# A change to a kernel

A Trainium2 kernel in Tile. Each change is traced through the code before it is run; then its result is given, and at the end why.

## The inputs

From the reference program:

~~~python
D_MODEL = 1024
BATCH = 1
SEQ = 4096
DEPTH = 1
CHUNK = 64
Q_BLOCK = 128
FOX_HEADS = 8
FOX_HEAD_DIM = 64
FOX_WIDTH = FOX_HEADS * FOX_HEAD_DIM
RET_HEADS = 4
RET_HEAD_DIM = 128
RET_WIDTH = RET_HEADS * RET_HEAD_DIM
D_MIX = FOX_WIDTH + RET_WIDTH
SPLIT_SIZES = [FOX_WIDTH, FOX_WIDTH, FOX_WIDTH, FOX_WIDTH, FOX_HEADS, RET_WIDTH, RET_WIDTH, RET_WIDTH, RET_WIDTH]
D_IN = sum(SPLIT_SIZES)
ROPE_BASE = 10000.0
NORM_EPS = 1e-6
GN_EPS = 1e-5
kernel_name = "hybrid_fox_retention_block"
_drawn_inputs = setup_inputs
def setup_inputs(seed: int = 0) -> dict:
    key = jax.random.key(seed)
    kx, kg1, kin, kfb, kout, kg2 = jax.random.split(key, 6)
    x = jax.random.normal(kx, (BATCH, SEQ, D_MODEL), jnp.float32)
    pre_norm_gain = 1.0 + 0.02 * jax.random.normal(kg1, (DEPTH, D_MODEL), jnp.float32)
    w_in = jax.random.normal(kin, (DEPTH, D_MODEL, D_IN), jnp.float32) * (D_MODEL ** -0.5)
    fox_forget_bias = jnp.linspace(1.0, 6.0, FOX_HEADS, dtype=jnp.float32)[None, :] + 0.01 * jax.random.normal(kfb, (DEPTH, FOX_HEADS), jnp.float32)
    w_out = jax.random.normal(kout, (DEPTH, D_MIX, D_MODEL), jnp.float32) * (D_MIX ** -0.5)
    post_norm_gain = 1.0 + 0.02 * jax.random.normal(kg2, (DEPTH, D_MODEL), jnp.float32)
    return {"x": x, "pre_norm_gain": pre_norm_gain, "w_in": w_in, "fox_forget_bias": fox_forget_bias, "w_out": w_out, "post_norm_gain": post_norm_gain}
def setup_inputs(seed=0):
    import zlib
    import numpy as np
    out = dict(_drawn_inputs(seed))
    spreads = {}
    factors = {}
    for name, (base, spread) in spreads.items():
        noise = np.random.default_rng([zlib.crc32(name.encode()), seed]).standard_normal(out[name].shape)
        drawn = base * np.exp(spread * noise) if base else spread * noise
        out[name] = __import__('jax').numpy.asarray(drawn.astype(out[name].dtype))
    for name, factor in factors.items():
        out[name] = (out[name] * factor).astype(out[name].dtype)
    return out
~~~

## The kernel

This version passes the check below.

~~~python
import math
from contextlib import ExitStack
import concourse.bass as bass
import concourse.tile as tile
from concourse import mybir
from concourse._compat import with_exitstack
F32 = mybir.dt.float32
F32R = mybir.dt.float32r
F16 = mybir.dt.float16
BF16 = mybir.dt.bfloat16
AF = mybir.ActivationFunctionType
ALU = mybir.AluOpType
AX = mybir.AxisListType
D = 1024
KT = 8
FH = 8
RH = 4
NEG = -1.0e30
NORM_EPS = 1e-6
GN_EPS = 1e-5
PSHIFT = 24.0
PASSES = ((0, 0), (0, 1), (1, 0))
COST_MM = 216.0
PLO_POOL = (1,)
@with_exitstack
def kernel_body(
    ctx: ExitStack,
    tc: tile.TileContext,
    x: bass.AP,
    pre_gain: bass.AP,
    w_in: bass.AP,
    fbias: bass.AP,
    w_out: bass.AP,
    post_gain: bass.AP,
    rope: bass.AP,
    cst: bass.AP,
    chunk_decay,
    out: bass.AP,
):
    nc = tc.nc
    S = x.shape[1]
    NT = S // 128
    NB = S // 512
    x2 = x[0]
    w2 = w_in[0]
    wo2 = w_out[0]
    out2 = out[0]
    KC = max(8, NB + 1)
    BUFS = dict(w=8, xt=8, kc=KC, vt=KC, s4=5, xq=4, lq=2, s2=9, z1=5, pf=2, ph=5, pl=5, sm=13, cc=2, st=2, mx=2, pv=2, gen=2)
    sbp = ctx.enter_context(tc.tile_pool(name="sbp", bufs=1))
    psp = ctx.enter_context(tc.tile_pool(name="psp", bufs=1, space=bass.MemoryType.PSUM))
    drp = ctx.enter_context(tc.tile_pool(name="drp", bufs=1, space=bass.MemoryType.DRAM))
    cnt = [0]
    def SB(tag, shape, dt=F32):
        cnt[0] += 1
        return sbp.tile(shape, dt, tag=tag, name=f"{tag}_{cnt[0]}", bufs=BUFS.get(tag, 1))
    def PS(tag):
        cnt[0] += 1
        return psp.tile([128, 512], F32, tag=tag, name=f"{tag}_{cnt[0]}", bufs=BUFS[tag])
    def DR(name, shape, dt=F32):
        return drp.tile(shape, dt, tag=name, name=name)
    def f32(ap):
        return ap.bitcast(F32)
    def mm(o, lhsT, rhs, start, stop):
        nc.tensor.matmul(out=o, lhsT=lhsT, rhs=rhs, start=start, stop=stop, skip_group_check=True)
    def dma(o, i):
        nc.sync.dma_start(out=o, in_=i)
    chains = []
    def spawn(gen):
        if next(gen, None) is not None:
            chains.append(gen)
    def tick():
        for c in list(chains):
            if next(c, None) is None:
                chains.remove(c)
    def flush():
        while chains:
            tick()
    def tt(o, a, b, op):
        nc.vector.tensor_tensor(out=o, in0=a, in1=b, op=op)
    def ts(o, a, s1, s2, op0, op1):
        nc.vector.tensor_scalar(out=o, in0=a, scalar1=s1, scalar2=s2, op0=op0, op1=op1)
    def stt(o, a, s, b, op0, op1):
        nc.vector.scalar_tensor_tensor(out=o, in0=a, scalar=s, in1=b, op0=op0, op1=op1)
    XT = DR("XT", [NB, KT, 128, 2, 512])
    QL = [DR(f"QL{h}", [2, 64, S]) for h in range(FH)]
    KL = [DR(f"KL{h}", [2, 64, S]) for h in range(FH)]
    CK = DR("CK", [3, FH, S])
    ZO = DR("ZO", [3, 512])
    VD = [DR(f"VD{g}", [4, 128, NT, 129], F16) for g in range(2)]
    ZD = [DR(f"ZD{g}", [4, 128, NT, 64]) for g in range(2)]
    MX = [DR(f"MX{b}", [KT, 128, 4, 128]) for b in range(NB)]
    NC1 = 256 + RH * 128 + 2 * RH
    csb = SB("csb", [128, NC1])
    tri = csb[:, 0:128]
    idf = csb[:, 128:256]
    dpt = csb[:, 256 : 256 + RH * 128].rearrange("p (h i) -> p h i", h=RH)
    kdec = csb[:, 256 + RH * 128 : 256 + RH * 128 + RH]
    epsp = csb[:, 256 + RH * 128 + RH : NC1]
    idb = SB("idb", [128, 128], BF16)
    maskT = SB("maskT", [128, 128], BF16)
    maskM = SB("maskM", [128, 128], BF16)
    gain = SB("gain", [128, KT])
    fbb = SB("fbb", [128, FH])
    wff = SB("wff", [128, KT, FH])
    nhalf = SB("nhalf", [128, 4])
    onesr = SB("onesr", [1, 128])
    vsc = [SB(f"vsc{g}", [128, 2]) for g in range(2)]
    state = [SB(f"state{h}", [128, 5, 128]) for h in range(2)]
    def setup():
        dma(gain, pre_gain[0].rearrange("(k p) -> p k", p=128))
        dma(csb, cst[:, 0:NC1])
    def setup2():
        dma(wff, w2[:, 2048 : 2048 + FH].rearrange("(k p) e -> p k e", p=128))
        dma(fbb, fbias[0:1, :].to_broadcast([128, FH]))
        nc.vector.memset(nhalf, -0.5)
        nc.vector.memset(onesr, 1.0)
        mk = SB("s2", [128, 2, 128])
        dma(mk, cst[:, NC1 : NC1 + 256].rearrange("p (a i) -> p a i", a=2))
        zo = SB("s2", [3, 512])
        nc.vector.memset(zo, 1.0)
        nc.vector.memset(zo[0:1], 0.0)
        dma(ZO, zo)
        on = SB("s2", [FH, 512])
        nc.vector.memset(on, 1.0)
        for b in range(NB):
            dma(CK[0, :, b * 512 : (b + 1) * 512], on)
        nc.vector.tensor_copy(out=idb, in_=idf)
        nc.vector.tensor_copy(out=maskT, in_=mk[:, 0, :])
        nc.vector.tensor_copy(out=maskM, in_=mk[:, 1, :])
    def w_raw(g, k):
        raw = SB("s4" if g else "kc", [128, 4, 256])
        if g < 4:
            base = 0 if g < 2 else 2048 + FH
            src = w2[k * 128 : (k + 1) * 128, base : base + 2048].rearrange("p (s c) -> p s c", s=4)
            dma(raw, src[:, :, (g % 2) * 256 : (g % 2) * 256 + 256])
        else:
            dma(raw, wo2[k * 128 : (k + 1) * 128, :].rearrange("p (s c) -> p s c", s=4))
        return raw
    def w_split(g, k, raw):
        wt = SB("w", [128, 2, 1024 + FH], F32R)
        r = raw.rearrange("p s c -> p (s c)")
        if g == 4:
            nc.scalar.copy(out=wt[:, 0, 0:1024], in_=r)
            tt(wt[:, 1, 0:1024], r, f32(wt[:, 0, 0:1024]), ALU.subtract)
            return wt
        if g == 0:
            parts = [(r[:, 0:768], 0, 768), (wff[:, k, :], 768, 776), (r[:, 768:1024], 776, 1032)]
        else:
            parts = [(r, 0, 1024)]
        gk = gain[:, k : k + 1]
        for src, a, b in parts:
            nc.scalar.activation(out=wt[:, 0, a:b], in_=src, func=AF.Copy, scale=gk)
            stt(wt[:, 1, a:b], src, gk, f32(wt[:, 0, a:b]), ALU.mult, ALU.subtract)
        return wt
    def v_scale(g, W):
        mk = SB("sm", [128, KT])
        for k in range(KT):
            nc.vector.tensor_reduce(out=mk[:, k : k + 1], in_=f32(W[k][:, 0, 512:768]), axis=AX.X, op=ALU.max, apply_absolute_value=True)
        m1 = SB("sm", [128, 1])
        nc.vector.tensor_reduce(out=m1, in_=mk, axis=AX.X, op=ALU.max)
        p = PS("gen")
        nc.tensor.transpose(p[0:1, 0:128], m1, idf)
        m2 = SB("sm", [1, 1])
        nc.vector.tensor_reduce(out=m2, in_=p[0:1, 0:128], axis=AX.X, op=ALU.max)
        ts(m2, m2, 1e-30, 1.0 / 32.0, ALU.max, ALU.mult)
        p2 = PS("gen")
        mm(p2[:, 0:1], onesr, m2, True, True)
        nc.vector.tensor_copy(out=vsc[g][:, 1:2], in_=p2[:, 0:1])
        nc.vector.reciprocal(out=vsc[g][:, 0:1], in_=vsc[g][:, 1:2])
        ts(vsc[g][:, 0:1], vsc[g][:, 0:1], 0.5, None, ALU.mult, ALU.bypass)
    def a_load(b, i):
        xs = []
        for t in (2 * i, 2 * i + 1):
            xt_ = SB("s4", [128, D])
            dma(xt_, x2[b * 512 + t * 128 : b * 512 + (t + 1) * 128, :])
            xs.append(xt_)
        return xs
    def ptt(o, a, b, op):
        nc.gpsimd.tensor_tensor(out=o, in0=a, in1=b, op=op)
    def rstd_of(ss, n, scale, eps):
        v, r, a = (SB("sm", [128, 4])[:, 0:n] for _ in range(3))
        nc.gpsimd.tensor_scalar(out=v, in0=ss[:, 0:n], scalar1=scale, scalar2=eps, op0=ALU.mult, op1=ALU.add)
        ptt(r, v, nhalf[:, 0:n], ALU.pow)
        ptt(a, r, r, ALU.mult)
        ptt(a, a, v, ALU.mult)
        nc.gpsimd.tensor_scalar(out=a, in0=a, scalar1=-0.5, scalar2=1.5, op0=ALU.mult, op1=ALU.add)
        ptt(r, r, a, ALU.mult)
        return r
    def a_norm(xs):
        ss = SB("sm", [128, 4])
        for t in range(2):
            junk = SB("s2", [128, D], BF16)
            nc.scalar.activation(out=junk, in_=xs[t], func=AF.Square, accum_out=ss[:, t : t + 1])
            yield 1
        r = rstd_of(ss, 2, 1.0 / D, NORM_EPS)
        yield 1
        yield 1
        for t in range(2):
            ts(xs[t], xs[t], r[:, t : t + 1], None, ALU.mult, ALU.bypass)
            yield 1
    def split_bank(p, o):
        nc.scalar.copy(out=o[:, 0, :], in_=p)
        tt(o[:, 1, :], p, f32(o[:, 0, :]), ALU.subtract)
    def a_k(b, xs, i, k, X):
        if i == 0:
            X.append(SB("xt" if b % 2 == 0 else "kc", [128, 2, 512], F32R))
        o = X[k]
        p = PS("gen")
        for t in range(2):
            nc.tensor.transpose(p[:, t * 128 : (t + 1) * 128], xs[t][:, k * 128 : (k + 1) * 128], idf)
        sl = slice(i * 256, i * 256 + 256)
        nc.scalar.copy(out=o[:, 0, sl], in_=p[:, 0:256])
        yield 1
        tt(o[:, 1, sl], p[:, 0:256], f32(o[:, 0, sl]), ALU.subtract)
        if i == 1:
            for _ in range(3):
                yield 1
            dma(XT[b, k], f32(o))
    def xt_load(b, k):
        o = SB("xt", [128, 2, 512], F32R)
        dma(f32(o), XT[b, k])
        return o
    def unit(outs, lhs, rhss):
        for k in range(KT):
            for i, (pw, px) in enumerate(PASSES):
                for o, r in zip(outs, rhss):
                    mm(o, lhs(k, pw, px), r(k, pw, px), k == 0 and i == 0, k == KT - 1 and i == 2)
            yield k
    def unit_T(W, X, col, p):
        return unit([p], lambda k, pw, px: W[k][:, pw, col : col + 128], [lambda k, pw, px: X[k][:, px, :]])
    def unit_N(W, X, t, cols, ps):
        return unit(
            ps,
            lambda k, pw, px: X[k][:, px, t * 128 : (t + 1) * 128],
            [lambda k, pw, px, c=c: W[k][:, pw, c[0] : c[1]] for c in cols],
        )
    def evac_qk(p, g, b, j):
        ih = 1 if j < 2 else 0
        if g == 0:
            hi, lo = SB("xq", [128, 512], F32R), SB("lq", [128, 512], F32R)
        else:
            st = SB("s4", [128, 2, 512], F32R)
            hi, lo = st[:, ih, :], st[:, 1 - ih, :]
        nc.scalar.copy(out=hi, in_=p)
        yield 1
        tt(lo, p, f32(hi), ALU.subtract)
        for _ in range(3):
            yield 1
        dst = QL if j < 2 else KL
        sl = slice(b * 512, (b + 1) * 512)
        for a in range(2):
            h = 4 * g + 2 * (j % 2) + a
            ps = slice(a * 64, (a + 1) * 64)
            if g == 0:
                dma(dst[h][ih, :, sl], f32(hi[ps]))
                dma(dst[h][1 - ih, :, sl], f32(lo[ps]))
            else:
                dma(dst[h][:, :, sl].rearrange("w p t -> p w t"), f32(st[ps]))
    def fox_stage():
        vst = SB("s4", [128, 4, 4, 129], F16)
        nc.gpsimd.memset(vst[:, :, :, 64:65], 1.0)
        return vst, [None]
    def evac_vz(pv_, pz, g, b, t, vst, zst, pf_=None, ff=None):
        if t % 2 == 0:
            zst[0] = SB("s2", [128, 4, 2, 64])
        zs = zst[0]
        f = vsc[g][:, 0:1]
        pvh = pv_.rearrange("p (h d) -> p h d", h=4)
        nc.scalar.activation(out=vst[:, :, t, 0:64], in_=pvh, func=AF.Copy, scale=f)
        th = SB("z1", [128, 256])
        nc.scalar.activation(out=th, in_=pz, func=AF.Tanh, scale=0.5)
        if pf_ is not None:
            tt(ff[:, t, :], pf_, fbb, ALU.add)
        yield 1
        stt(vst[:, :, t, 65:129], pvh, f, vst[:, :, t, 0:64], ALU.mult, ALU.subtract)
        stt(zs[:, :, t % 2, :], th.rearrange("p (h d) -> p h d", h=4), 1.0, pz.rearrange("p (h d) -> p h d", h=4), ALU.add, ALU.mult)
        for _ in range(3):
            yield 1
        if t % 2:
            dma(ZD[g][:, :, 4 * b + t - 1 : 4 * b + t + 1, :].rearrange("h p t d -> p h (t d)"), zs.rearrange("p h t d -> p h (t d)"))
        if t == 3:
            dma(VD[g][:, :, 4 * b : 4 * b + 4, :].rearrange("h p t d -> p h (t d)"), vst.rearrange("p h t d -> p h (t d)"))
    def forget_block(b, ff):
        n = 4 * FH
        f = ff.rearrange("p t h -> p (t h)")
        a = SB("sm", [128, n])
        e = SB("sm", [128, n])
        y = SB("sm", [128, n])
        q = SB("sm", [128, n])
        y2 = SB("sm", [128, n])
        yield 1
        yield 1
        stt(a, f, -1.0, f, ALU.mult, ALU.min)
        yield 1
        nc.scalar.activation(out=e, in_=a, func=AF.Exp)
        yield 1
        ts(y, e, 2.0, None, ALU.add, ALU.bypass)
        yield 1
        nc.vector.reciprocal(out=y, in_=y)
        yield 1
        tt(y, y, e, ALU.mult)
        yield 1
        tt(y2, y, y, ALU.mult)
        yield 1
        ts(q, y2, 1.0 / 17.0, None, ALU.mult, ALU.bypass)
        for c in (15.0, 13.0, 11.0, 9.0, 7.0, 5.0, 3.0):
            yield 1
            stt(q, q, 1.0 / c, y2, ALU.add, ALU.mult)
        yield 1
        stt(q, q, 1.0, y, ALU.add, ALU.mult)
        ts(a, f, 0.0, None, ALU.min, ALU.bypass)
        yield 1
        lf = SB("sm", [128, 4, FH])
        stt(lf.rearrange("p t h -> p (t h)"), q, -2.0, a, ALU.mult, ALU.add)
        yield 1
        yield 1
        p = PS("gen")
        for t in range(4):
            mm(p[0:FH, t * 128 : (t + 1) * 128], lf[:, t, :], tri, t == 0, t == 3)
        yield 1
        c = SB("s2", [FH, 512])
        carry = carries[-1]
        for t in range(4):
            sl = slice(t * 128, (t + 1) * 128)
            if t == 0 and carry is None:
                nc.vector.tensor_copy(out=c[:, sl], in_=p[0:FH, sl])
            else:
                prev = carry[:, 511:512] if t == 0 else c[:, t * 128 - 1 : t * 128]
                ts(c[:, sl], p[0:FH, sl], prev, None, ALU.add, ALU.bypass)
            yield 1
        carries.append(c)
        hi, lo = SB("xq", [FH, 512], F32R), SB("lq", [FH, 512], F32R)
        nc.scalar.activation(out=hi, in_=c, func=AF.Copy, scale=-8.0)
        yield 1
        stt(lo, c, -8.0, f32(hi), ALU.mult, ALU.subtract)
        for _ in range(3):
            yield 1
        dma(CK[1, :, b * 512 : (b + 1) * 512], f32(hi))
        dma(CK[2, :, b * 512 : (b + 1) * 512], f32(lo))
    carries = [None]
    def phase_f0():
        setup()
        xa = a_load(0, 0)
        raws = [w_raw(0, 0)]
        xb = a_load(0, 1)
        raws.append(w_raw(0, 1))
        setup2()
        spawn(a_norm(xa))
        flush()
        W = []
        X = []
        for k in range(KT):
            W.append(w_split(0, k, raws[k]))
            if k + 2 < KT:
                raws.append(w_raw(0, k + 2))
            spawn(a_k(0, xa, 0, k, X))
            tick()
        spawn(a_norm(xb))
        flush()
        for k in range(KT):
            spawn(a_k(0, xb, 1, k, X))
            tick()
        v_scale(0, W)
        for b in range(NB):
            more = b + 1 < NB
            nX = []
            todo = []
            if more:
                xa = a_load(b + 1, 0)
                xb = a_load(b + 1, 1)
                todo = [(xa, 0, k) for k in range(KT)] + [(xb, 1, k) for k in range(KT)]
            ff = SB("sm", [128, 4, FH])
            ticks = [0]
            def f0_tick(last_k=None):
                ticks[0] += 1
                n = ticks[0]
                tick()
                if more:
                    if n == 9:
                        spawn(a_norm(xa))
                    if n == 18:
                        spawn(a_norm(xb))
                    if n >= 28 and n % 2 == 0 and todo:
                        xs, i, k = todo.pop(0)
                        spawn(a_k(b + 1, xs, i, k, nX))
            for j in range(4):
                p = PS("st")
                for k in unit_T(W, X, j * 128, p):
                    f0_tick()
                spawn(evac_qk(p, 0, b, j))
            vst, zst = fox_stage()
            for t in range(4):
                pa = PS("mx")
                pb = PS("pv")
                last = not more and t == 3
                for k in unit_N(W, X, t, ((512, 776), (776, 1032)), [pa[:, 0:264], pb[:, 0:256]]):
                    f0_tick()
                    if last:
                        f1.pre(k)
                spawn(evac_vz(pa[:, 0:256], pb[:, 0:256], 0, b, t, vst, zst, pa[:, 256:264], ff))
            assert not todo
            spawn(forget_block(b, ff))
            X = nX
        flush()
    class Group:
        def __init__(self, g):
            self.g = g
            self.W, self.X, self.raws = [], [], []
            self.done = 0
        def pre(self, k):
            self.raws.append(w_raw(self.g, k))
            if k >= 1:
                self.W.append(w_split(self.g, k - 1, self.raws[k - 1]))
            if self.g < 4:
                self.X.append(xt_load(0, k))
        def finish_pre(self):
            for k in (KT - 1,):
                self.W.append(w_split(self.g, k, self.raws[k]))
    f1, r0, r1, og = Group(1), Group(2), Group(3), Group(4)
    nxt_group = {1: r0, 2: r1, 3: og}
    def group_blocks(G):
        X = G.X
        for b in range(NB):
            nX = []
            def hook(k, b=b, nX=nX):
                if b + 1 < NB:
                    nX.append(xt_load(b + 1, k))
                else:
                    nxt_group[G.g].pre(k)
            yield b, X, hook
            G.done = b + 1
            X = nX
    def fill_f1():
        G = f1
        G.finish_pre()
        W = G.W
        yield 10000.0
        v_scale(1, W)
        for b, X, hook in group_blocks(G):
            for j in range(4):
                p = PS("gen")
                for k in unit_T(W, X, j * 128, p):
                    yield 3 * COST_MM
                spawn(evac_qk(p, 1, b, j))
            vst, zst = fox_stage()
            for t in range(4):
                p = PS("gen")
                for k in unit_N(W, X, t, ((512, 1024),), [p]):
                    if t == 3:
                        hook(k)
                    yield 3 * COST_MM
                spawn(evac_vz(p[:, 0:256], p[:, 256:512], 1, b, t, vst, zst))
    def rope_evac(p, rp, o):
        t2 = SB("s2", [128, 512])
        tt(o, p, rp[:, 0, :], ALU.mult)
        yield 1
        tt(t2[0:64], p[64:128], rp[0:64, 1, :], ALU.mult)
        yield 1
        tt(t2[64:128], p[0:64], rp[64:128, 1, :], ALU.mult)
        yield 1
        tt(o, o, t2, ALU.add)
    def group_norm(o, b, h, zz):
        o3 = o.rearrange("p (c i) -> p c i", c=4)
        mv = SB("sm", [128, 4, 2])
        bs = SB("sm", [128, 4, 6])
        yield 1
        for c in range(4):
            nc.vector.bn_stats(out=bs[:, c, :], in_=o3[:, c, :])
            if c % 2:
                yield 1
        for c in range(4):
            nc.vector.bn_aggr(out=mv[:, c, :], in_=bs[:, c, :])
        yield 1
        r = rstd_of(mv[:, :, 1], 4, 1.0, epsp[:, h : h + 1])
        for _ in range(3):
            yield 1
        for c in range(4):
            ts(o3[:, c, :], o3[:, c, :], mv[:, c, 0:1], r[:, c : c + 1], ALU.subtract, ALU.mult)
            if c % 2:
                yield 1
        stt(o3, o3, 0.5, zz, ALU.mult, ALU.mult)
        yield 1
        yield 1
        dma(MX[b][4 + h], o3)
    def retention(b, g, hh, qT, kT, vt, zt):
        h = 2 * (g - 2) + hh
        cd = chunk_decay[h]
        cs = [slice(c * 128, (c + 1) * 128) for c in range(4)]
        vh = slice(hh * 128, (hh + 1) * 128)
        pt = PS("gen")
        for c in range(4):
            nc.tensor.transpose(pt[:, cs[c]], kT[:, cs[c]], idf)
        yield 4 * 109
        kd = SB("s2", [128, 512])
        nc.scalar.activation(out=kd, in_=pt, func=AF.Copy, scale=kdec[:, h : h + 1])
        yield 0
        psc = PS("gen")
        for c in range(4):
            mm(psc[:, cs[c]], kT[:, cs[c]], qT[:, cs[c]], c == 0, c == 3)
        yield 4 * 218
        sT = SB("s2", [128, 512])
        tt(
            sT.rearrange("p (c i) -> p c i", c=4),
            psc.rearrange("p (c i) -> p c i", c=4),
            dpt[:, h : h + 1, :].to_broadcast([128, 4, 128]),
            ALU.mult,
        )
        yield 0
        pu = PS("gen")
        for c in range(4):
            mm(pu[:, cs[c]], kd[:, cs[c]], vt[:, c, vh], c == 0, c == 3)
        yield 4 * 218
        sa = state[hh]
        sl5 = [(4 * b + c) % 5 for c in range(5)]
        if b == 0:
            nc.vector.memset(sa[:, 0, :], 0.0)
        for c in range(4):
            stt(sa[:, sl5[c + 1], :], sa[:, sl5[c], :], cd, pu[:, cs[c]], ALU.mult, ALU.add)
        yield 0
        po = PS("gen")
        for c in range(4):
            mm(po[:, cs[c]], sT[:, cs[c]], vt[:, c, vh], c == 0, False)
            mm(po[:, cs[c]], qT[:, cs[c]], sa[:, sl5[c], :], False, c == 3)
        yield 8 * 218
        o = SB("s2", [128, 512])
        nc.scalar.copy(out=o, in_=po)
        spawn(group_norm(o, b, h, zt[:, :, vh]))
        yield 0
    def evac_r(p, t, vt, zt):
        nc.scalar.copy(out=vt[:, t, :], in_=p[:, 0:256])
        th = SB("z1", [128, 256])
        nc.scalar.activation(out=th, in_=p[:, 256:512], func=AF.Tanh, scale=0.5)
        yield 1
        stt(zt[:, t, :], th, 1.0, p[:, 256:512], ALU.add, ALU.mult)
    def fill_r(G):
        g = G.g
        G.finish_pre()
        W = G.W
        yield 10000.0
        rets = []
        def pump(k):
            if k not in (3, 4, 6, 7):
                return 0
            while rets:
                c = next(rets[0], None)
                if c is not None:
                    return c
                rets.pop(0)
            return 0
        for b, X, hook in group_blocks(G):
            vt = SB("s4", [128, 4, 256])
            zt = SB("s4", [128, 4, 256])
            for t in range(4):
                p = PS("gen")
                for k in unit_N(W, X, t, ((512, 1024),), [p]):
                    yield 3 * COST_MM + pump(k)
                spawn(evac_r(p, t, vt, zt))
                if t == 2:
                    rp = SB("s4", [128, 2, 512])
                    dma(rp, rope[b])
            for hh in range(2):
                qk = []
                for j in (hh, 2 + hh):
                    p = PS("gen")
                    for k in unit_T(W, X, j * 128, p):
                        if j == 3:
                            hook(k)
                        yield 3 * COST_MM + pump(k)
                    o = SB("s2", [128, 512])
                    spawn(rope_evac(p, rp, o))
                    qk.append(o)
                rets.append(retention(b, g, hh, qk[0], qk[1], vt, zt))
        for _ in range(3):
            yield 1000.0
        while rets:
            yield 1000.0 + pump(3)
    items = [(h, qb) for h in range(FH) for qb in range(NB)]
    attn_done = {}
    chunks = {}
    chunk_list = [(h, c) for h in range(FH) for c in range(NB)]
    need_f1 = [lambda n: None]
    def load_chunk(h, c):
        if h >= 4:
            need_f1[0](c + 1)
        kc = SB("kc", [128, 2, 512], F32R)
        sl = slice(c * 512, (c + 1) * 512)
        dma(f32(kc[:, 0, :]), KL[h].rearrange("w p t -> (w p) t")[:, sl])
        dma(f32(kc[0:3, 1, :]), CK[:, h, sl])
        dma(f32(kc[3:67, 1, :]), KL[h][0, :, sl])
        vt = SB("vt", [128, 4, 129], F16)
        dma(vt, VD[h // 4][h % 4, :, 4 * c : 4 * c + 4, :])
        chunks[h, c] = (kc, vt)
    xqs = {}
    lqs = {}
    def load_x(n):
        if n >= len(items):
            return
        h, qb = items[n]
        if h >= 4:
            need_f1[0](qb + 1)
        xq = SB("xq", [128, 512], F32R)
        sl = slice(qb * 512, (qb + 1) * 512)
        dma(f32(xq[0:3, :]), ZO)
        dma(f32(xq[3:67, :]), QL[h][1, :, sl])
        xqs[n] = xq
    def load_lq(n):
        if n >= len(items):
            return
        h, qb = items[n]
        lq = SB("lq", [128, 512], F32R)
        dma(f32(lq), QL[h].rearrange("w p t -> (w p) t")[:, qb * 512 : (qb + 1) * 512])
        z = SB("z1", [128, 4, 64])
        dma(z, ZD[h // 4][h % 4, :, 4 * qb : 4 * qb + 4, :])
        lqs[n] = (lq, z)
    def max_tiles(n):
        if n >= len(items):
            return
        h, qb = items[n]
        xq = xqs[n]
        mrow = SB("mrow", [128, 4, NB])
        for t in range(4):
            for c in range(qb + 1):
                kc, _ = chunks[h, c]
                diag = c == qb
                w = 128 * (t + 1) if diag else 512
                wm = max(w, 256)
                p = PS("mx")
                mm(p[:, 0:wm], xq[0:67, t * 128 : (t + 1) * 128], kc[0:67, 1, 0:wm], True, not diag)
                if diag:
                    mm(p[:, w - 128 : w], idb, maskM, False, True)
                nc.vector.tensor_reduce(out=mrow[:, t, c : c + 1], in_=p[:, 0:w], axis=AX.X, op=ALU.max)
                yield 1
        spawn(max_row(xq, mrow, qb))
    def max_row(xq, mrow, qb):
        m4 = SB("sm", [128, 4])
        nc.vector.tensor_reduce(out=m4, in_=mrow[:, :, 0 : qb + 1], axis=AX.X, op=ALU.max, negate=True)
        yield 1
        p = PS("mx")
        for t in range(4):
            nc.tensor.transpose(p[0:1, t * 128 : (t + 1) * 128], m4[:, t : t + 1], idf)
        yield 1
        ts(xq[0:1, :], p[0:1, :], PSHIFT, None, ALU.add, ALU.bypass)
    def drain(gen):
        for _ in gen:
            pass
    def attention():
        for i in range(min(len(chunk_list), BUFS["kc"])):
            load_chunk(*chunk_list[i])
        cpos = [BUFS["kc"]]
        for n in range(4):
            load_x(n)
        for n in range(2):
            load_lq(n)
        drain(max_tiles(0))
        drain(max_tiles(1))
        flush()
        pvq = []
        LAG = 3
        def plo(kt):
            return nc.gpsimd.tensor_tensor if PLO_POOL[kt % len(PLO_POOL)] else nc.vector.tensor_tensor
        def emit_pv():
            it, kt, i, ph, pl, first, last = pvq.pop(0)
            h, qb = items[it["n"]]
            _, vt = chunks_use[it["n"], kt]
            if first:
                it["acc"] = [PS("pv"), PS("pv")]
            for t in range(max(0, i), 4):
                a = it["acc"][t // 2]
                o = (t % 2) * 256
                sl = slice(t * 128, (t + 1) * 128)
                v = vt[:, kt % 4, :]
                mm(a[:, o : o + 129], ph[:, sl], v, first and t % 2 == 0, False)
                mm(a[:, o : o + 65], pl[:, sl], v[:, 0:65], False, i == t)
            if qb == NB - 1 and kt % 4 == 3 and cpos[0] < len(chunk_list):
                load_chunk(*chunk_list[cpos[0]])
                cpos[0] += 1
            if i == 1 or last:
                b = 0 if i == 1 else 1
                if b == 0:
                    it["ac"] = SB("s2", [128, 4, 129])
                nc.scalar.copy(
                    out=it["ac"][:, 2 * b : 2 * b + 2, :],
                    in_=it["acc"][b].rearrange("p (t d) -> p t d", t=2)[:, :, 0:129],
                )
            if last:
                spawn(finish_item(it))
        def finish_item(it):
            h, qb = items[it["n"]]
            ac = it["ac"]
            z = it["z"]
            rec = SB("sm", [128, 4, 1])
            o = ac[:, :, 0:64]
            yield 1
            nc.vector.reciprocal(out=rec, in_=ac[:, :, 64:65])
            tt(o, o, ac[:, :, 65:129], ALU.add)
            yield 1
            ts(rec, rec, vsc[h // 4][:, 1:2], None, ALU.mult, ALU.bypass)
            tt(o, o, z, ALU.mult)
            yield 1
            tt(o, o, rec.to_broadcast([128, 4, 64]), ALU.mult)
            for _ in range(3):
                yield 1
            dma(MX[qb][h // 2][:, :, (h % 2) * 64 : (h % 2) * 64 + 64], o)
            attn_done[h, qb] = True
        chunks_use = {}
        for n, (h, qb) in enumerate(items):
            xq = xqs.pop(n)
            lq, z = lqs.pop(n)
            it = dict(n=n, z=z)
            mg = max_tiles(n + 2)
            nm = 4 * (items[n + 2][1] + 1) + 1 if n + 2 < len(items) else 0
            steps = 4 * (qb + 1)
            em = 0
            for kt in range(steps):
                c, kk = kt // 4, kt % 4
                kc, vt = chunks[h, c]
                chunks_use[n, kt] = (kc, vt)
                i = kt - 4 * qb
                q0 = max(0, i) * 128
                qm = min(q0, 256)
                st = PS("st")
                mm(st[:, qm:512], kc[0:67, 1, kk * 128 : (kk + 1) * 128], xq[0:67, qm:512], True, False)
                mm(st[:, qm:512], kc[:, 0, kk * 128 : (kk + 1) * 128], lq[:, qm:512], False, i < 0)
                if i >= 0:
                    mm(st[:, q0 : q0 + 128], idb, maskT, False, True)
                pf = SB("pf", [128, 512])
                ph = SB("ph", [128, 512], F16)
                pl = SB("pl", [128, 512], F16)
                nc.scalar.activation(out=pf[:, q0:512], in_=st[:, q0:512], func=AF.Exp, scale=0.125)
                nc.scalar.activation(out=ph[:, q0:512], in_=st[:, q0:512], func=AF.Exp, scale=0.125)
                plo(kt)(out=pl[:, q0:512], in0=pf[:, q0:512], in1=ph[:, q0:512], op=ALU.subtract)
                pvq.append((it, kt, i, ph, pl, kt == 0, kt == steps - 1))
                tgt = (nm * (kt + 1)) // steps
                while em < tgt:
                    em += 1
                    next(mg, None)
                if len(pvq) > LAG:
                    emit_pv()
                yield 1000.0 * (512 - q0) / 512
            drain(mg)
            load_x(n + 4)
            load_lq(n + 2)
        while pvq:
            emit_pv()
    def fill_o():
        G = og
        G.finish_pre()
        W = G.W
        gb = SB("s4", [128, D])
        dma(gb, post_gain[0:1, :].to_broadcast([128, D]))
        yield 10000.0
        banks = [0]
        def bank():
            banks[0] += 1
            return PS("gen" if attn_alive[0] else ("gen", "st", "mx")[banks[0] % 3])
        def prep(n):
            b, t = n // 4, n % 4
            mxt = SB("s4", [128, KT, 128])
            dma(mxt, MX[b][:, :, t, :].rearrange("e p d -> p e d"))
            X = []
            yield 0
            for half in range(2):
                p = bank()
                for e in range(4):
                    nc.tensor.transpose(p[:, e * 128 : (e + 1) * 128], mxt[:, half * 4 + e, :], idf)
                o = SB("xt", [128, 2, 512], F32R)
                split_bank(p, o)
                X += [o[:, :, e * 128 : (e + 1) * 128] for e in range(4)]
                yield 440
            Xs[n] = X
        def o_half(p, y, ss, hf, gb):
            junk = SB("s2", [128, 512], BF16)
            nc.scalar.activation(out=junk, in_=p, func=AF.Square, accum_out=ss[:, hf : hf + 1])
            tt(y[:, hf * 512 : (hf + 1) * 512], p, gb[:, hf * 512 : (hf + 1) * 512], ALU.mult)
            yield 1
        def o_final(y, ss, xr, r0_):
            yield 1
            ptt(ss[:, 2:3], ss[:, 0:1], ss[:, 1:2], ALU.add)
            r = rstd_of(ss[:, 2:3], 1, 1.0 / D, NORM_EPS)
            for _ in range(3):
                yield 1
            stt(y, y, r[:, 0:1], xr, ALU.mult, ALU.add)
            yield 1
            dma(out2[r0_ : r0_ + 128, :], y)
        Xs = {}
        for n in range(NT):
            b, t = n // 4, n % 4
            if n == 0 or (n not in preps):
                preps[n] = None
                while not all((h, b) in attn_done for h in range(FH)):
                    yield -1
                flush()
                yield from prep(n)
            r0_ = n * 128
            tag = "s4" if attn_alive[0] else "kc"
            xr = SB(tag, [128, D])
            dma(xr, x2[r0_ : r0_ + 128, :])
            y = SB(tag, [128, D])
            ss = SB("sm", [128, 4])
            X = Xs.pop(n)
            nxt = None
            for hf in range(2):
                p = bank()
                if n + 1 < NT and nxt is None and all((h, (n + 1) // 4) in attn_done for h in range(FH)):
                    flush()
                    preps[n + 1] = nxt = prep(n + 1)
                    next(nxt)
                for k in unit(
                    [p],
                    lambda k, pw, px: X[k][:, px, :],
                    [lambda k, pw, px: W[k][:, pw, hf * 512 : (hf + 1) * 512]],
                ):
                    yield 3 * COST_MM
                    if hf == 1 and nxt is not None and k in (1, 4):
                        yield next(nxt)
                spawn(o_half(p, y, ss, hf, gb))
            if nxt is not None:
                for c in nxt:
                    yield c
            spawn(o_final(y, ss, xr, r0_))
        flush()
    preps = {}
    attn_alive = [True]
    def fillers():
        yield from fill_f1()
        yield from fill_r(r0)
        yield from fill_r(r1)
        yield from fill_o()
    with tc.manual_schedule():
        phase_f0()
        fg = fillers()
        alive = [True]
        def step_fill():
            try:
                tick()
                return next(fg)
            except StopIteration:
                alive[0] = False
                return -1
        def need(n):
            while f1.done < n and alive[0]:
                step_fill()
            flush()
        need_f1[0] = need
        RATIO = 1.18
        credit = 0.0
        for c in attention():
            tick()
            credit = min(credit + c * RATIO, 4000.0)
            while credit > 0 and alive[0]:
                u = step_fill()
                if u < 0:
                    break
                credit -= u
        attn_alive[0] = False
        flush()
        while alive[0]:
            if step_fill() < 0 and alive[0]:
                raise RuntimeError("the filler is blocked")
def _constants(S):
    import numpy as np
    half = 64
    f = np.float32
    inv = (f(1.0) / (f(10000.0) ** (np.arange(half, dtype=f) / f(half)))).astype(f)
    ang = (np.arange(S, dtype=f)[:, None] * inv[None, :]).astype(f)
    cos = np.cos(ang.astype(np.float64)).astype(f).T
    sin = np.sin(ang.astype(np.float64)).astype(f).T
    tab = np.stack([np.concatenate([cos, cos], 0), np.concatenate([-sin, sin], 0)], 0)
    rope = np.ascontiguousarray(tab.reshape(2, 128, S // 512, 512).transpose(2, 1, 0, 3))
    lg = np.log1p(-np.exp(np.linspace(math.log(1.0 / 32), math.log(1.0 / 512), RH)))
    dk = 128.0 ** -0.5
    i = np.arange(128)
    ii, jj = i[None, :], i[:, None]
    tri = (jj <= ii).astype(f)
    mT = np.where(jj > ii, f(NEG), f(0.0)).astype(f)
    parts = [tri, np.eye(128, dtype=f)]
    for h in range(RH):
        same = (ii // 64) == (jj // 64)
        earlier = (jj // 64) < (ii // 64)
        dist = np.where(same, np.abs(ii - jj), ii - jj)
        d = np.where(same | earlier, np.exp(lg[h] * dist), 0.0)
        parts.append((d * np.exp(-lg[h] * (ii + 1.0)) * dk).astype(f))
    parts.append(np.stack([np.exp(lg[h] * (127.0 - i)) * dk for h in range(RH)], 1).astype(f))
    parts.append(np.stack([GN_EPS * np.exp(-2.0 * lg[h] * (i + 1.0)) for h in range(RH)], 1).astype(f))
    parts += [mT, np.ascontiguousarray(mT.T)]
    cst = np.ascontiguousarray(np.concatenate(parts, 1))
    return rope, cst, [float(np.exp(lg[h] * 128.0)) for h in range(RH)]
_INS = ["x", "pre_norm_gain", "w_in", "fox_forget_bias", "w_out", "post_norm_gain"]
def kernel(**inputs):
    import numpy as _np
    import concourse.bacc as _bacc
    import concourse.tile as _tile
    from concourse import mybir as _mybir
    from concourse.bass_utils import run_bass_kernel_spmd as _run
    nc = _bacc.Bacc("TRN2", target_bir_lowering=False, num_devices=1, dynamic_dma_scratch_size=1024)
    arrays, args = {}, []
    shape = inputs["x"].shape
    rope, cst, decay = _constants(shape[1])
    named = [(n, inputs[n]) for n in _INS] + [("rope", rope), ("cst", cst)]
    for name, a in named:
        a = _np.ascontiguousarray(a)
        arrays[f"in_{name}_dram"] = a
        args.append(nc.dram_tensor(f"in_{name}_dram", a.shape, _mybir.dt.from_np(a.dtype), kind="ExternalInput").ap())
    out = nc.dram_tensor("out_0_dram", shape, _mybir.dt.from_np(_np.dtype("float32")), kind="ExternalOutput").ap()
    with _tile.TileContext(nc) as tc:
        kernel_body(tc, *args, decay, out)
    r = _run(nc, [arrays], core_ids=[0])
    return r.results[0]["out_0_dram"]
~~~

## The check

Each version is built for the chip and then run in the instruction-level simulator with its race detector on. The run must end, and the outputs must be finite and agree with the reference within bounds. A version can fail by a data race, a semaphore race, a deadlock, NaN or inf, wrong values, a read of memory that it has not written, or a refusal by the build. The simulator fills memory that was never written with NaN and refuses most reads of bytes that still belong to an earlier tile. Tile gives a tile its slot at its first write; tiles of one tag take their slots in the order in which the code first writes them, while other ready work may be reordered; a deadlock over slots is found when the kernel is built.

## Change 1, to the kernel above

~~~diff
--- before.py
+++ after.py
@@ -102,7 +102,6 @@
     maskM = SB("maskM", [128, 128], BF16)
     gain = SB("gain", [128, KT])
     fbb = SB("fbb", [128, FH])
-    wff = SB("wff", [128, KT, FH])
     nhalf = SB("nhalf", [128, 4])
     onesr = SB("onesr", [1, 128])
     vsc = [SB(f"vsc{g}", [128, 2]) for g in range(2)]
@@ -111,7 +110,6 @@
         dma(gain, pre_gain[0].rearrange("(k p) -> p k", p=128))
         dma(csb, cst[:, 0:NC1])
     def setup2():
-        dma(wff, w2[:, 2048 : 2048 + FH].rearrange("(k p) e -> p k e", p=128))
         dma(fbb, fbias[0:1, :].to_broadcast([128, FH]))
         nc.vector.memset(nhalf, -0.5)
         nc.vector.memset(onesr, 1.0)
@@ -129,50 +127,59 @@
         nc.vector.tensor_copy(out=maskT, in_=mk[:, 0, :])
         nc.vector.tensor_copy(out=maskM, in_=mk[:, 1, :])
     def w_raw(g, k):
-        raw = SB("s4" if g else "kc", [128, 4, 256])
-        if g < 4:
-            base = 0 if g < 2 else 2048 + FH
-            src = w2[k * 128 : (k + 1) * 128, base : base + 2048].rearrange("p (s c) -> p s c", s=4)
-            dma(raw, src[:, :, (g % 2) * 256 : (g % 2) * 256 + 256])
+        rows = slice(k * 128, (k + 1) * 128)
+        raw = SB("s4", [128, 1024 + (FH if g == 0 else 0)])
+        if g == 4:
+            dma(raw, wo2[rows, :])
+            return raw
+        base = 0 if g < 2 else 2048 + FH
+        src = w2[rows, base : base + 2048].rearrange("p (s c) -> p s c", s=4)[:, :, (g % 2) * 256 : (g % 2) * 256 + 256]
+        if g == 0:
+            dma(raw[:, 0:768].rearrange("p (s c) -> p s c", s=3), src[:, 0:3])
+            dma(raw[:, 768:776], w2[rows, 2048 : 2048 + FH])
+            dma(raw[:, 776:1032], src[:, 3])
         else:
-            dma(raw, wo2[k * 128 : (k + 1) * 128, :].rearrange("p (s c) -> p s c", s=4))
+            dma(raw.rearrange("p (s c) -> p s c", s=4), src)
         return raw
     def w_split(g, k, raw):
         wt = SB("w", [128, 2, 1024 + FH], F32R)
-        r = raw.rearrange("p s c -> p (s c)")
+        n = raw.shape[1]
+        hi, lo = wt[:, 0, 0:n], wt[:, 1, 0:n]
         if g == 4:
-            nc.scalar.copy(out=wt[:, 0, 0:1024], in_=r)
-            tt(wt[:, 1, 0:1024], r, f32(wt[:, 0, 0:1024]), ALU.subtract)
-            return wt
-        if g == 0:
-            parts = [(r[:, 0:768], 0, 768), (wff[:, k, :], 768, 776), (r[:, 768:1024], 776, 1032)]
+            nc.scalar.copy(out=hi, in_=raw)
+            tt(lo, raw, f32(hi), ALU.subtract)
         else:
-            parts = [(r, 0, 1024)]
-        gk = gain[:, k : k + 1]
-        for src, a, b in parts:
-            nc.scalar.activation(out=wt[:, 0, a:b], in_=src, func=AF.Copy, scale=gk)
-            stt(wt[:, 1, a:b], src, gk, f32(wt[:, 0, a:b]), ALU.mult, ALU.subtract)
+            gk = gain[:, k : k + 1]
+            nc.scalar.activation(out=hi, in_=raw, func=AF.Copy, scale=gk)
+            stt(lo, raw, gk, f32(hi), ALU.mult, ALU.subtract)
         return wt
     def v_scale(g, W):
         mk = SB("sm", [128, KT])
         for k in range(KT):
             nc.vector.tensor_reduce(out=mk[:, k : k + 1], in_=f32(W[k][:, 0, 512:768]), axis=AX.X, op=ALU.max, apply_absolute_value=True)
+            if k + 1 < KT:
+                yield 1
         m1 = SB("sm", [128, 1])
         nc.vector.tensor_reduce(out=m1, in_=mk, axis=AX.X, op=ALU.max)
+        yield 1
         p = PS("gen")
         nc.tensor.transpose(p[0:1, 0:128], m1, idf)
         m2 = SB("sm", [1, 1])
         nc.vector.tensor_reduce(out=m2, in_=p[0:1, 0:128], axis=AX.X, op=ALU.max)
+        yield 1
         ts(m2, m2, 1e-30, 1.0 / 32.0, ALU.max, ALU.mult)
+        yield 1
         p2 = PS("gen")
         mm(p2[:, 0:1], onesr, m2, True, True)
+        yield 1
         nc.vector.tensor_copy(out=vsc[g][:, 1:2], in_=p2[:, 0:1])
-        nc.vector.reciprocal(out=vsc[g][:, 0:1], in_=vsc[g][:, 1:2])
+        nc.vector.reciprocal(out=vsc[g][:, 0:1], in_=p2[:, 0:1])
+        yield 1
         ts(vsc[g][:, 0:1], vsc[g][:, 0:1], 0.5, None, ALU.mult, ALU.bypass)
-    def a_load(b, i):
+    def a_load(b, n0, n1, tag="s4"):
         xs = []
-        for t in (2 * i, 2 * i + 1):
-            xt_ = SB("s4", [128, D])
+        for t in range(n0, n1):
+            xt_ = SB(tag, [128, D])
             dma(xt_, x2[b * 512 + t * 128 : b * 512 + (t + 1) * 128, :])
             xs.append(xt_)
         return xs
@@ -188,32 +195,34 @@
         ptt(r, r, a, ALU.mult)
         return r
     def a_norm(xs):
+        n = len(xs)
         ss = SB("sm", [128, 4])
-        for t in range(2):
+        for t in range(n):
             junk = SB("s2", [128, D], BF16)
             nc.scalar.activation(out=junk, in_=xs[t], func=AF.Square, accum_out=ss[:, t : t + 1])
             yield 1
-        r = rstd_of(ss, 2, 1.0 / D, NORM_EPS)
-        yield 1
-        yield 1
-        for t in range(2):
+        r = rstd_of(ss, n, 1.0 / D, NORM_EPS)
+        yield 1
+        yield 1
+        for t in range(n):
             ts(xs[t], xs[t], r[:, t : t + 1], None, ALU.mult, ALU.bypass)
             yield 1
     def split_bank(p, o):
         nc.scalar.copy(out=o[:, 0, :], in_=p)
         tt(o[:, 1, :], p, f32(o[:, 0, :]), ALU.subtract)
-    def a_k(b, xs, i, k, X):
-        if i == 0:
-            X.append(SB("xt" if b % 2 == 0 else "kc", [128, 2, 512], F32R))
+    def a_k(b, xs, t0, k, X):
+        if t0 == 0:
+            X.append(SB("kc" if b % 2 == 0 else "xt", [128, 2, 512], F32R))
         o = X[k]
+        n = len(xs)
         p = PS("gen")
-        for t in range(2):
+        for t in range(n):
             nc.tensor.transpose(p[:, t * 128 : (t + 1) * 128], xs[t][:, k * 128 : (k + 1) * 128], idf)
-        sl = slice(i * 256, i * 256 + 256)
-        nc.scalar.copy(out=o[:, 0, sl], in_=p[:, 0:256])
-        yield 1
-        tt(o[:, 1, sl], p[:, 0:256], f32(o[:, 0, sl]), ALU.subtract)
-        if i == 1:
+        sl = slice(t0 * 128, (t0 + n) * 128)
+        nc.scalar.copy(out=o[:, 0, sl], in_=p[:, 0 : n * 128])
+        yield 1
+        tt(o[:, 1, sl], p[:, 0 : n * 128], f32(o[:, 0, sl]), ALU.subtract)
+        if t0 + n == 4:
             for _ in range(3):
                 yield 1
             dma(XT[b, k], f32(o))
@@ -341,55 +350,63 @@
     carries = [None]
     def phase_f0():
         setup()
-        xa = a_load(0, 0)
-        raws = [w_raw(0, 0)]
-        xb = a_load(0, 1)
-        raws.append(w_raw(0, 1))
+        xs = a_load(0, 0, 4, "xt")
+        raws = [w_raw(0, 0), w_raw(0, 1)]
         setup2()
-        spawn(a_norm(xa))
+        spawn(a_norm(xs))
         flush()
         W = []
         X = []
+        banks = [PS("st"), PS("st"), PS("mx"), PS("mx")]
+        units = []
+        vs = v_scale(0, W)
         for k in range(KT):
             W.append(w_split(0, k, raws[k]))
             if k + 2 < KT:
                 raws.append(w_raw(0, k + 2))
-            spawn(a_k(0, xa, 0, k, X))
+            spawn(a_k(0, xs, 0, k, X))
             tick()
-        spawn(a_norm(xb))
-        flush()
-        for k in range(KT):
-            spawn(a_k(0, xb, 1, k, X))
+            if k == 0:
+                units = [unit_T(W, X, j * 128, banks[j]) for j in range(4)]
+            for u in units:
+                next(u)
+            next(vs)
+        chains.append(vs)
+        for j in range(4):
+            spawn(evac_qk(banks[j], 0, 0, j))
             tick()
-        v_scale(0, W)
         for b in range(NB):
             more = b + 1 < NB
             nX = []
             todo = []
             if more:
-                xa = a_load(b + 1, 0)
-                xb = a_load(b + 1, 1)
-                todo = [(xa, 0, k) for k in range(KT)] + [(xb, 1, k) for k in range(KT)]
+                xa = a_load(b + 1, 0, 2)
+                xb = a_load(b + 1, 2, 4)
+                todo = [(xa, 0, k) for k in range(KT)] + [(xb, 2, k) for k in range(KT)]
             ff = SB("sm", [128, 4, FH])
-            ticks = [0]
-            def f0_tick(last_k=None):
+            ticks = [0 if b else 16]
+            def f0_tick():
                 ticks[0] += 1
                 n = ticks[0]
                 tick()
                 if more:
-                    if n == 9:
+                    if n == 9 or (b == 0 and n == 17):
                         spawn(a_norm(xa))
                     if n == 18:
                         spawn(a_norm(xb))
-                    if n >= 28 and n % 2 == 0 and todo:
-                        xs, i, k = todo.pop(0)
-                        spawn(a_k(b + 1, xs, i, k, nX))
-            for j in range(4):
-                p = PS("st")
-                for k in unit_T(W, X, j * 128, p):
-                    f0_tick()
-                spawn(evac_qk(p, 0, b, j))
+                    if n >= 28 and (n % 2 == 0 or b == 0) and todo:
+                        xs, t0, k = todo.pop(0)
+                        spawn(a_k(b + 1, xs, t0, k, nX))
+            if b:
+                for j in range(4):
+                    p = PS("st")
+                    for k in unit_T(W, X, j * 128, p):
+                        f0_tick()
+                    spawn(evac_qk(p, 0, b, j))
             vst, zst = fox_stage()
+            if not more:
+                flush()
+                attn_prologue()
             for t in range(4):
                 pa = PS("mx")
                 pb = PS("pv")
@@ -436,7 +453,7 @@
         G.finish_pre()
         W = G.W
         yield 10000.0
-        v_scale(1, W)
+        spawn(v_scale(1, W))
         for b, X, hook in group_blocks(G):
             for j in range(4):
                 p = PS("gen")
@@ -635,7 +652,8 @@
     def max_row(xq, mrow, qb):
         m4 = SB("sm", [128, 4])
         nc.vector.tensor_reduce(out=m4, in_=mrow[:, :, 0 : qb + 1], axis=AX.X, op=ALU.max, negate=True)
-        yield 1
+        for _ in range(3):
+            yield 1
         p = PS("mx")
         for t in range(4):
             nc.tensor.transpose(p[0:1, t * 128 : (t + 1) * 128], m4[:, t : t + 1], idf)
@@ -644,10 +662,16 @@
     def drain(gen):
         for _ in gen:
             pass
+    cpos = [0]
+    def attn_prologue():
+        if NB > 2:
+            for i in range(NB - 2):
+                load_chunk(*chunk_list[i])
+            cpos[0] = NB - 2
     def attention():
-        for i in range(min(len(chunk_list), BUFS["kc"])):
-            load_chunk(*chunk_list[i])
-        cpos = [BUFS["kc"]]
+        while cpos[0] < min(len(chunk_list), BUFS["kc"]):
+            load_chunk(*chunk_list[cpos[0]])
+            cpos[0] += 1
         for n in range(4):
             load_x(n)
         for n in range(2):
@@ -670,8 +694,12 @@
                 o = (t % 2) * 256
                 sl = slice(t * 128, (t + 1) * 128)
                 v = vt[:, kt % 4, :]
-                mm(a[:, o : o + 129], ph[:, sl], v, first and t % 2 == 0, False)
-                mm(a[:, o : o + 65], pl[:, sl], v[:, 0:65], False, i == t)
+                if first and t % 2 == 0:
+                    mm(a[:, o : o + 129], ph[:, sl], v, True, False)
+                    mm(a[:, o : o + 65], pl[:, sl], v[:, 0:65], False, i == t)
+                else:
+                    mm(a[:, o : o + 65], pl[:, sl], v[:, 0:65], False, False)
+                    mm(a[:, o : o + 129], ph[:, sl], v, False, i == t)
             if qb == NB - 1 and kt % 4 == 3 and cpos[0] < len(chunk_list):
                 load_chunk(*chunk_list[cpos[0]])
                 cpos[0] += 1
@@ -735,7 +763,8 @@
                 while em < tgt:
                     em += 1
                     next(mg, None)
-                if len(pvq) > LAG:
+                if kt % 2 and len(pvq) > LAG:
+                    emit_pv()
                     emit_pv()
                 yield 1000.0 * (512 - q0) / 512
             drain(mg)
@@ -754,12 +783,21 @@
         def bank():
             banks[0] += 1
             return PS("gen" if attn_alive[0] else ("gen", "st", "mx")[banks[0] % 3])
+        def load_mx(n):
+            mxt = SB("s4", [128, KT, 128])
+            dma(mxt, MX[n // 4][:, :, n % 4, :].rearrange("e p d -> p e d"))
+            mxs[n] = mxt
+        def ready(n):
+            return all((h, n // 4) in attn_done for h in range(FH))
+        def fetch(n):
+            while len(mxs) < 2 and mpos[0] < NT and mpos[0] <= n and ready(mpos[0]):
+                load_mx(mpos[0])
+                mpos[0] += 1
+        mxs = {}
+        mpos = [0]
         def prep(n):
-            b, t = n // 4, n % 4
-            mxt = SB("s4", [128, KT, 128])
-            dma(mxt, MX[b][:, :, t, :].rearrange("e p d -> p e d"))
+            mxt = mxs.pop(n)
             X = []
-            yield 0
             for half in range(2):
                 p = bank()
                 for e in range(4):
@@ -785,12 +823,12 @@
             dma(out2[r0_ : r0_ + 128, :], y)
         Xs = {}
         for n in range(NT):
-            b, t = n // 4, n % 4
-            if n == 0 or (n not in preps):
-                preps[n] = None
-                while not all((h, b) in attn_done for h in range(FH)):
+            if n not in Xs:
+                while not ready(n):
                     yield -1
                 flush()
+                fetch(n)
+                yield 4000.0
                 yield from prep(n)
             r0_ = n * 128
             tag = "s4" if attn_alive[0] else "kc"
@@ -802,25 +840,22 @@
             nxt = None
             for hf in range(2):
                 p = bank()
-                if n + 1 < NT and nxt is None and all((h, (n + 1) // 4) in attn_done for h in range(FH)):
-                    flush()
-                    preps[n + 1] = nxt = prep(n + 1)
-                    next(nxt)
+                fetch(n + 2)
+                if hf == 1 and n + 1 in mxs:
+                    nxt = prep(n + 1)
                 for k in unit(
                     [p],
                     lambda k, pw, px: X[k][:, px, :],
                     [lambda k, pw, px: W[k][:, pw, hf * 512 : (hf + 1) * 512]],
                 ):
                     yield 3 * COST_MM
-                    if hf == 1 and nxt is not None and k in (1, 4):
+                    if nxt is not None and k in (1, 4):
                         yield next(nxt)
                 spawn(o_half(p, y, ss, hf, gb))
             if nxt is not None:
-                for c in nxt:
-                    yield c
+                next(nxt, None)
             spawn(o_final(y, ss, xr, r0_))
         flush()
-    preps = {}
     attn_alive = [True]
     def fillers():
         yield from fill_f1()
~~~

### Trace

1. The diff, in order:
   - `wff` goes. `w_raw` puts every group in `s4`, and group 0 gets 1032 columns from three DMAs.
   - `w_split` becomes one pass.
   - `v_scale` becomes a generator; its reciprocal reads PSUM `p2`.
   - `a_load`, `a_norm` and `a_k` take 2 or 4 tiles; X moves to `kc` for even blocks and `xt` for odd.
   - `phase_f0` runs block 0's four q/k units during the weight load, in `st` and `mx` banks. The last block calls `attn_prologue`.
   - `fill_f1` spawns `v_scale`. `max_row` yields twice more.
   - `cpos` moves out of `attention`. The two PV matmuls swap order; `emit_pv` runs in pairs.
   - `fill_o` prefetches `MX` into `s4` and loses its `flush()` before `prep(n + 1)`.

2. Weights. `raw` is 1032 × 4 = 4128 B, and `vst` in `s4` is already 4·4·129·2 = 4128 B, so the slot does not grow. Columns 0:768, 768:776 and 776:1032 are all written by DMA before `w_split` reads all 1032. No reader of `wff` remains. ScalarE writes `hi` and VectorE writes `lo`, both in SBUF, as a scaled copy and a subtraction. The layout still matches `unit_N`'s (512,776) and (776,1032).

3. First block. S=4096 gives NB=8, KC=9. `xs` takes four `xt` slots, X eight `kc` slots. At k=0, `spawn(a_k)` transposes into 512 columns of one `gen` bank and copies hi; `tick()` writes lo. Only then does `next(u)` issue step 0. At k=7 the same holds, so W[k] and X[k] are written before each read. `next(vs)` at k reads W[k], already appended; the eighth call does k=7 and `m1`.

4. Is `vsc[0]` ready for `evac_vz`? The four ticks of the j loop do transpose and reduce, `ts`, matmul, then copy and reciprocal. Tick 5, in the first `unit_N` step, multiplies by 0.5. `evac_vz` comes after eight such steps. The reciprocal has a single PSUM input on VectorE, which is legal.

5. `lq` has 2 slots. `evac_qk` writes lo one tick after spawning and emits its DMA three ticks later. With one tick per j, lo0 comes at tick 1, lo1 at 2, lo2 at 3, and DMA0 only at tick 4. Does lo2 wait for ever? It sits on VectorE and needs DMA0 to finish. DMA0 needs hi0 and lo0, both earlier, and on the SP queue only X stores precede it, whose lo halves are earlier VectorE work. lo3 needs DMA1, behind four x loads; their `s4` slots came free with earlier `w_split` work. No path leads back to lo2 or lo3: a stall in which code order exceeds the slots, but no cycle between queues.

6. Block 0 ticks run n=17 to 48. `a_norm` is spawned at 17 and 18 and scales its last tile by 23. The 16 `a_k` pop at n=28 to 43, so `assert not todo` holds; the last lo comes at 44. For b≥1, 64 ticks give even n from 28 to 58, which is 16 pops. X alternates kc, xt, kc; block 7 is in `xt`. `f1.pre(k)` loads `xt` after step k of t=3, the last read of X[k], so one slot is free each time.

7. `attn_prologue` in block 7 loads chunks (0,0) to (0,5) into `kc`, whose X belonged to block 6 and is finished. `flush()` has emitted `forget_block(6)`, VD and KL of earlier blocks, so every DRAM byte read has its writer emitted. `attention` then loads up to 9 chunks, the slot count.

8. `gen` in `fill_f1`: does `p2` overlap two unit banks? Credits: −8820 after the first yield, and 325 at item 1, kt=6, where `v_scale` is spawned. Counting ticks from there, `p` lives inside tick 8 and `p2` from tick 10 to 11, between unit steps 6 and 7. Unit j=1 starts at tick 13. Two banks at most. `vsc[1]` is complete at tick 12, long before its first use.

9. `max_row` now needs four ticks after its spawn. It is spawned by item n's last step at the latest; that yield plus item n+1's at least four steps gives five ticks before item n+2 reads `xq`. Row 0 is written in time.

10. PV order. For t=0, ph starts the bank and clears its bits; for t=1, pl goes first with no start. The Trainium skill's PSUM page states that a matmul without `first_mm` overwrites where the bit is clear and adds where it is set. So pl writes 65 columns, and ph adds there and overwrites the other 64. The sum is the same.

11. Pairs: the queue reaches 4 at odd kt and drops to 2, so `ph` and `pl` hold 4 of 5 slots. In (h,7), PV kt=3 is emitted at step 5 and loads (h+1,1); `max_tiles` first needs it when em=2, at step 7.

12. `s4` in `fill_o` with attention alive. At n=1: gb, mxt2, xr0, y0, xr1 are five, and `fetch(3)` writes mxt3 as a sixth, before `o_final(0)` has ticked. The SP queue waits for the `stt` that reads xr0, four ticks later on VectorE. Does that `stt` depend on a DMA behind mxt3? It needs y, `r` from GpSimd, and VectorE work of about two attention steps, whose inputs came with `load_x` and `load_lq` at least two items earlier. No cycle appears. y1 is first written eight steps later, after y0's store.

13. `prep(n+1)` gets its two steps at k=1 and 4, and the final `next` sets `Xs`. The one `flush()` at n=0 emits all retention stores before any `MX` load. `ready` guards the fox half. `bank()` holds two `gen` banks at most.

14. Weighing. Values, bits and bytes hold up. The riskiest accesses are the third `lq` tile in step 5 and the sixth `s4` tile in step 12, where a slot's release is written later in the code than the need. Each closes because nothing that the releasing instruction needs lies behind the blocked one on its queue. A stricter slot order would make these a build-time deadlock, the main remaining risk. The forecast is a pass.

Verdict before the run: it passes the check (chance of passing: 70 in 100).

### Result

The version passed the check.

## Why change 1 passed

A near version read memory that it had not written, or went out of bounds:

~~~text
RuntimeError: Attempt to read data for sbuf tensor vsc0_9_102 (id: 14) accessed memory that's uninitialized
~~~

From that version to this one:

~~~diff
--- before.py
+++ after.py
@@ -158,24 +158,21 @@
         for k in range(KT):
             nc.vector.tensor_reduce(out=mk[:, k : k + 1], in_=f32(W[k][:, 0, 512:768]), axis=AX.X, op=ALU.max, apply_absolute_value=True)
-            yield 1
+            if k + 1 < KT:
+                yield 1
         m1 = SB("sm", [128, 1])
         nc.vector.tensor_reduce(out=m1, in_=mk, axis=AX.X, op=ALU.max)
-        for _ in range(3):
-            yield 1
-        p = PS("mx")
+        yield 1
+        p = PS("gen")
         nc.tensor.transpose(p[0:1, 0:128], m1, idf)
         m2 = SB("sm", [1, 1])
-        yield 1
         nc.vector.tensor_reduce(out=m2, in_=p[0:1, 0:128], axis=AX.X, op=ALU.max)
         yield 1
         ts(m2, m2, 1e-30, 1.0 / 32.0, ALU.max, ALU.mult)
-        for _ in range(3):
-            yield 1
-        p2 = PS("mx")
+        yield 1
+        p2 = PS("gen")
         mm(p2[:, 0:1], onesr, m2, True, True)
         yield 1
         nc.vector.tensor_copy(out=vsc[g][:, 1:2], in_=p2[:, 0:1])
-        yield 1
-        nc.vector.reciprocal(out=vsc[g][:, 0:1], in_=vsc[g][:, 1:2])
+        nc.vector.reciprocal(out=vsc[g][:, 0:1], in_=p2[:, 0:1])
         yield 1
         ts(vsc[g][:, 0:1], vsc[g][:, 0:1], 0.5, None, ALU.mult, ALU.bypass)
@@ -363,4 +360,5 @@
         banks = [PS("st"), PS("st"), PS("mx"), PS("mx")]
         units = []
+        vs = v_scale(0, W)
         for k in range(KT):
             W.append(w_split(0, k, raws[k]))
@@ -373,8 +371,9 @@
             for u in units:
                 next(u)
+            next(vs)
+        chains.append(vs)
         for j in range(4):
             spawn(evac_qk(banks[j], 0, 0, j))
             tick()
-        spawn(v_scale(0, W))
         for b in range(NB):
             more = b + 1 < NB
~~~

The easiest thing to break was the timing of `v_scale(0, W)` against the first `evac_vz`, which reads `vsc[g][:, 0:1]` as soon as it is spawned. Tile adds waits for writers already traced but cannot wait for a write that the code emits after the read. That follows from the order of emission in the code, and the message names the tile.

In the near version `spawn(v_scale(0, W))` came after the q/k loop. Its 1st call reduced k=0, the 9th wrote `m1`, the 17th issued the `p2` matmul, the 18th copied `vsc[g][:, 1:2]`, and only the 19th first wrote column 0. The spawn plus eight `f0_tick` calls of `unit_N` at t=0 make 9 calls, so `evac_vz` read column 0 unwritten. At t=1, 17 calls were still too few. The message, uninitialized `vsc0`, fits.

Here `next(vs)` runs beside the eight weight steps, so call 8 does k=7 and `m1`. After `chains.append(vs)` the four `tick()` calls are calls 9 to 12, and call 12 writes both columns. The first `f0_tick` is call 13 and multiplies by 0.5. Seven more ticks pass before `evac_vz`.

On a chip. No chip run of this version is shown, and a pass in the simulator leaves that open.

The trace in hindsight. The forecast was right, and step 4 decided it with correct tick counts.

Step 8, "between unit steps 6 and 7": counting k from 0, the `p2` matmul (tick 10) comes before step 6 and its read (tick 11) after step 6, so `p2` spans one step. Two `gen` banks still suffice.

Step 13, "The one flush() at n=0": `flush()` stands under `if n not in Xs`, so it runs for every such n, and another ends `fill_o`. The ordering claim survives.

Steps 5 and 12 rested on how slots are released. The result settles that the build found no deadlock and the simulator saw no stale read. Step 14 ranked those two above the `vsc` timing, where the near version failed.

To carry over. When straight-line setup becomes a generator advanced by ticks, count the calls up to its last write of each shared tile and compare them with the ticks before the first reader is emitted.
